# A change to a kernel

A Trainium2 kernel in Tile. Each change is traced through the code before it is run; then its result is given, and at the end why.

## The inputs

From the reference program:

~~~python
D_MODEL = 1024
BATCH = 1
SEQ = 256
DEPTH = 2
N_A_LAYERS = DEPTH // 2
N_B_LAYERS = DEPTH - N_A_LAYERS
DN_ALPHA = (2.0 * DEPTH) ** 0.25
DN_BETA = (8.0 * DEPTH) ** -0.25
LN_EPS = 1e-5
HEAD_NORM_EPS = 1e-6
MIX_WIDTH = D_MODEL
MEM_LEN = 256
MEM_HEADS = 4
MEM_HEAD_DIM = D_MODEL // 16
MEM_WIDTH = MEM_HEADS * MEM_HEAD_DIM
GLA_HEADS = 4
GLA_DV = (MIX_WIDTH - MEM_WIDTH) // GLA_HEADS
GLA_DK = GLA_DV // 2
GLA_GATE_RANK = 16
GLA_TAU = 16.0
GLA_CHUNK = 64
GLA_QK_WIDTH = GLA_HEADS * GLA_DK
GLA_V_WIDTH = GLA_HEADS * GLA_DV
DIL_PAIRS = ((128, 1), (512, 4), (2048, 16))
DIL_GROUPS = len(DIL_PAIRS)
DIL_SLOTS = 6
DIL_HEAD_DIM = (MIX_WIDTH - MEM_WIDTH) // DIL_SLOTS
DIL_BLOCK = 128
DIL_Q_WIDTH = DIL_GROUPS * DIL_SLOTS * DIL_HEAD_DIM
DIL_KV_WIDTH = DIL_SLOTS * DIL_HEAD_DIM
PEER_N_KEYS = 128
PEER_EXPERTS = PEER_N_KEYS * PEER_N_KEYS
PEER_HEADS = 8
PEER_TOPK = 16
PEER_QDIM = 256
PEER_HALF = PEER_QDIM // 2
PEER_TOKEN_BLOCK = 128
A_IN_WIDTH = A_M1
def setup_inputs(seed: int = 0) -> dict:
    key = jax.random.key(seed)
    ks = jax.random.split(key, 20)
    n = jax.random.normal
    D = D_MODEL
    return {
        'x': n(ks[0], (BATCH, SEQ, D), jnp.float32),
        'mem': n(ks[1], (BATCH, MEM_LEN, D), jnp.float32),
        'a_w_in': n(ks[2], (N_A_LAYERS, D, A_IN_WIDTH), jnp.float32) * D ** -0.5,
        'a_w_gate2': n(ks[3], (N_A_LAYERS, GLA_GATE_RANK, GLA_QK_WIDTH), jnp.float32) * GLA_GATE_RANK ** -0.5,
        'a_b_gate': 0.02 * n(ks[4], (N_A_LAYERS, GLA_QK_WIDTH), jnp.float32),
        'a_norm_g': 1.0 + 0.02 * n(ks[5], (N_A_LAYERS, GLA_V_WIDTH), jnp.float32),
        'b_w_in': n(ks[6], (N_B_LAYERS, D, B_IN_WIDTH), jnp.float32) * D ** -0.5,
        'shared_w_kv': n(ks[7], (D, 2 * DIL_KV_WIDTH), jnp.float32) * D ** -0.5,
        'w_mem_kv': n(ks[8], (DEPTH, D, 2 * MEM_WIDTH), jnp.float32) * D ** -0.5,
        'w_out': n(ks[9], (DEPTH, MIX_WIDTH, D), jnp.float32) * (MIX_WIDTH ** -0.5 * DN_BETA),
        'ln_mix_g': 1.0 + 0.02 * n(ks[10], (DEPTH, D), jnp.float32),
        'ln_mix_b': 0.02 * n(ks[11], (DEPTH, D), jnp.float32),
        'ln_ffn_g': 1.0 + 0.02 * n(ks[12], (DEPTH, D), jnp.float32),
        'ln_ffn_b': 0.02 * n(ks[13], (DEPTH, D), jnp.float32),
        'peer_w_q': n(ks[14], (DEPTH, D, PEER_HEADS * PEER_QDIM), jnp.float32) * D ** -0.5,
        'peer_sub_keys': n(ks[15], (DEPTH, 2, PEER_N_KEYS, PEER_HALF), jnp.float32) * PEER_HALF ** -0.5,
        'peer_u': n(ks[16], (DEPTH, PEER_EXPERTS, D), jnp.float32) * D ** -0.5,
        'peer_v': n(ks[17], (DEPTH, PEER_EXPERTS, D), jnp.float32) * (DN_BETA * PEER_HEADS ** -0.5),
    }
def setup_inputs(seed=0):
    import zlib
    import numpy as np
    out = dict(_drawn_inputs(seed))
    spreads = {}
    factors = {'a_b_gate': 8.0, 'a_norm_g': 22.514, 'mem': 2.753}
    for name, (base, spread) in spreads.items():
        noise = np.random.default_rng([zlib.crc32(name.encode()), seed]).standard_normal(out[name].shape)
        drawn = base * np.exp(spread * noise) if base else spread * noise
        out[name] = jnp.asarray(drawn.astype(out[name].dtype))
    for name, factor in factors.items():
        out[name] = (out[name] * factor).astype(out[name].dtype)
    return out
~~~

## The kernel

This version passes the check below. Parts that the changes do not touch are left out, as marked.

~~~python
import math
from contextlib import ExitStack
import concourse.bass as bass
import concourse.tile as tile
from concourse import mybir
from concourse.masks import make_identity
from concourse._compat import with_exitstack
F32 = mybir.dt.float32
F32R = mybir.dt.float32r
F16 = mybir.dt.float16
I32 = mybir.dt.int32
U32 = mybir.dt.uint32
AF = mybir.ActivationFunctionType
ALU = mybir.AluOpType
AX = mybir.AxisListType
PSUM = bass.MemoryType.PSUM
P = 128
D = 1024
T = 256
NT = 2
NC = 8
ALPHA = 4.0 ** 0.25
LN_EPS = 1e-5
HEAD_EPS = 1e-6
G_HEADS, G_DK, G_DV, G_RANK, G_CHUNK = 4, 96, 192, 16, 64
A_Q, A_K, A_V, A_R, A_G, A_M = 0, 384, 768, 1536, 2304, 2320
SLOTS = 6
HEADS, TOPK, KEYS = 8, 16, 128
CH = 32
RAW, SPL = 3, 4
LOAD, SPLIT = 2, 3
LATE = 3
MS, GA, DE = 1, 1, 4
BETW = 2
ABUF = 3
GSC = 2048.0
EARLY = 32
GHW = (1.14, 0.6, 0.6, 0.6)
class Trunk:
    def __init__(self, ctx, tc, args, out):
        self.ctx, self.tc, self.nc = ctx, tc, tc.nc
        self.a, self.out = args, out
        self.ev = []
        self.nw2 = self.nsplit = 0
        self.cons = ctx.enter_context(tc.tile_pool(name="cons", bufs=1))
        self.st = ctx.enter_context(tc.tile_pool(name="st", bufs=2))
        self.ps = ctx.enter_context(tc.tile_pool(name="ps", bufs=4, space=PSUM))
        self.dr = ctx.enter_context(tc.tile_pool(name="dr", bufs=1, space=bass.MemoryType.DRAM))
        self.pa = ctx.enter_context(tc.tile_pool(name="pa", bufs=1, space=PSUM))
    def do(self, f, *a):
        self.ev.append(("do", f, a, False, 0.0))
    def fill(self, weight, f, *a):
        self.ev.append(("do", f, a, True, weight))
    def free(self, k):
        self.ev.append(("free", k))
    def block(self, kind, src, use, part=0):
        self.ev.append(("blk", kind, src, use, part))
    def take(self):
        e, self.ev = self.ev, []
        return e
    @staticmethod
    def merge(main, side):
        whole = sum(e[4] for e in side)
        res, k, got = [], 0, 0.0
        for i, e in enumerate(main):
            res.append(e)
            while k < len(side) and got + side[k][4] / 2 <= (i + 1) * whole / len(main):
                got += side[k][4]
                res.append(side[k])
                k += 1
        return res + side[k:]
    @staticmethod
    def weave(main, plan):
        res, n = [], -1
        for e in main:
            res.append(e)
            if e[0] == "blk":
                n += 1
                for at, steps in plan:
                    if at == n:
                        res += steps
        return res
    def step(self, f, *a):
        return [("do", f, a, False, 0.0)]
    def drive(self, ev):
        blocks = [e for e in ev if e[0] == "blk"]
# ... lines 87 to 91 left out
        raw, done = {}, {}
        at = loaded = split = 0
        def load(upto):
            nonlocal loaded
            while loaded < min(len(loads), upto):
                raw[loaded] = self.load(loads[loaded][1], loads[loaded][2])
                loaded += 1
# ... lines 99 to 104 left out
        def splits(upto):
            nonlocal split
            while split < min(len(blocks), upto, caps[0] if caps else upto):
                load(unit[split] + 1)
                done[split] = self.split(*blocks[split][1:3], raw[unit[split]], blocks[split][4])
                split += 1
# ... lines 111 to 138 left out
    def load(self, kind, src):
        nc = self.nc
        r = self.st.tile([P, 2 * D], F32, name="raw", tag="raw", bufs=RAW)
# ... lines 142 to 151 left out
        if kind == "vp":
            for i in range(4):
                nc.sync.dma_start(
                    out=r[32 * i:32 * i + 32].rearrange("p (c n) -> p c n", c=NC),
                    in_=src[256 * i:256 * i + 256].rearrange("(c q) n -> q c n", q=32))
            return r
        n = src.shape[1]
        r = r[:, :NC * n]
        nc.sync.dma_start(out=r.rearrange("p (c n) -> p c n", n=n), in_=src.rearrange("(c p) n -> p c n", p=P))
        return r
    def split(self, kind, src, r, part):
        nc = self.nc
# ... lines 164 to 170 left out
        self.nsplit += 1
        lo = (nc.vector if vector else nc.gpsimd).tensor_tensor
        if kind[0] == "u":
            l = self.st.tile([P, 8, 4, 32], F32R, name="ul", tag="sl", bufs=SPL)
            h = self.st.tile([P, 8, 4, 32], F32R, name="uh", tag="sh", bufs=SPL)
            t = self.st.tile([P, 8, 4, 32], F32, name="ut", tag="ut", bufs=2)
            nc.vector.transpose(t, r.rearrange("p (j c q) -> p c j q", j=4, c=NC))
            nc.scalar.activation(h, t, AF.Copy)
            lo(l, t, h, ALU.subtract)
            return h.rearrange("p c j q -> p c (j q)"), l.rearrange("p c j q -> p c (j q)")
        h = self.st.tile([P, D], F32R, name="vh", tag="sh", bufs=SPL)
        l = self.st.tile([P, D], F32R, name="vl", tag="sl", bufs=SPL)
        if cols:
            h, l = (x[:, :NC * n].rearrange("p (c n) -> p c n", c=NC) for x in (h, l))
        nc.scalar.activation(h, r, AF.Copy)
        lo(l, r, h, ALU.subtract)
        return h, l
    def mm3(self, out, sh, sl, mh, ml, start, stop, skip=False):
        mm = self.nc.tensor.matmul
        mm(out, lhsT=sh, rhs=mh, start=start, stop=False, skip_group_check=skip)
        mm(out, lhsT=sh, rhs=ml, start=False, stop=False, skip_group_check=skip)
        mm(out, lhsT=sl, rhs=mh, start=False, stop=stop, skip_group_check=skip)
    def w(self, shape=None, name="w"):
        return self.ps.tile(shape or [P, 512], F32, name=name, tag="w", bufs=4)
    def w2(self, shape=None, name="w2"):
        if "acc" in self.s:
            return self.w(shape, name)
        self.nw2 = (self.nw2 + 1) % 4
        return self.pa.tile(shape or [P, 512], F32, name=name, tag="acc%d%d" % divmod(self.nw2, 2), bufs=1)
    def proj_t(self, x, src, kind="vc", evac=None, part=0, late=False):
        def use(wh, wl):
            xh, xl = x()
            ps = self.w(name="pt")[:wh.shape[2], :T]
            for c in range(NC):
                self.mm3(ps, wh[:, c], wl[:, c], xh[:, c], xl[:, c], c == 0, c == NC - 1)
            return lambda: evac(ps) if late else (evac(ps), None)[1]
        self.block(kind, src, use, part)
    def proj_n(self, x, src, evac):
        hold = {}
        def use(part, wh, wl):
# ... lines 211 to 213 left out
            for t in range(NT):
                if part == 0:
                    hold[t] = self.w(name="pn")
                for c in range(4):
                    k = 4 * part + c
                    self.mm3(hold[t][:, :256], xh[:, k, P * t:P * t + P], xl[:, k, P * t:P * t + P],
                             wh[:, c], wl[:, c], k == 0, k == NC - 1)
            if part:
                return lambda: ([evac(t, hold[t][:, :256]) for t in range(NT)], None)[1]
        for part in range(2):
            self.block("vn", src, lambda h, l, part=part: use(part, h, l), part)
    def consts(self):
        nc, c = self.nc, self.cons
        self.ident = c.tile([P, P], F32, name="ident")
        make_identity(nc, self.ident)
        self.places = c.tile([P, TOPK, TOPK], F16, name="places")
        nc.gpsimd.iota(self.places, pattern=[[1, TOPK], [0, TOPK]], base=0, channel_multiplier=0,
                       allow_small_or_imprecise_dtypes=True)
        self.eps_ln = c.tile([P, 1], F32, name="eps_ln")
        nc.vector.memset(self.eps_ln, LN_EPS)
        self.eps_hd = c.tile([P, 1], F32, name="eps_hd")
        nc.vector.memset(self.eps_hd, HEAD_EPS)
        self.keysT = c.tile([P, 2, P], F32, name="keysT")
        self.kmT = c.tile([P, 2, T], F32, name="kmT")
        self.vm = c.tile([P, NT, 256], F32, name="vm")
        self.spill = [self.dr.tile([T, D], F32, name=f"spill{i}") for i in range(3)]
    def root(self, s, v, scale, eps):
        n = v.shape[1]
        self.nc.scalar.activation(s[:, n:2 * n], v, AF.Sqrt, bias=eps, scale=scale)
    def newton(self, out, s, v, scale, eps):
        nc, n = self.nc, v.shape[1]
        ve, t, y = (s[:, n * k:n * k + n] for k in range(3))
        nc.vector.tensor_scalar(ve, v, scale, eps, op0=ALU.mult, op1=ALU.add)
        nc.vector.reciprocal(y, t)
        if n == 1:
            nc.vector.scalar_tensor_tensor(t, y, ve, y, op0=ALU.mult, op1=ALU.mult)
        else:
            nc.vector.tensor_tensor(t, y, y, ALU.mult)
            nc.vector.tensor_tensor(t, t, ve, ALU.mult)
        nc.vector.tensor_scalar(t, t, -0.5, 1.5, op0=ALU.mult, op1=ALU.add)
        nc.vector.tensor_tensor(out, y, t, ALU.mult)
    def pair(self, pool, tag):
        return (pool.tile([P, NC, T], F32R, name=tag + "h", tag=tag + "h", bufs=1),
                pool.tile([P, NC, T], F32R, name=tag + "l", tag=tag + "l", bufs=1))
    def transposed(self, dst, src, t):
        nc = self.nc
        h, l = dst
        ts = slice(P * t, P * t + P)
        for c in range(0, NC, 4):
            ps = self.w2([P, 4, P], name="tp")
            for k in range(4):
                nc.tensor.transpose(ps[:, k], src[:, P * (c + k):P * (c + k + 1)], self.ident)
            nc.scalar.activation(h[:, c:c + 4, ts], ps, AF.Copy)
            nc.vector.tensor_tensor(l[:, c:c + 4, ts], ps, h[:, c:c + 4, ts], ALU.subtract)
    def ln_load(self, g, b, n, tag):
        nc, s = self.nc, self.s
        if n == 0:
            r = s["ln"] = s["x"]
            s["squares"] = s["vv"].rearrange("p t d -> p (t d)")[:, :D]
        else:
            r = s["ln"] = self.pl.tile([P, 7, D], F32, name="rows", tag=tag, bufs=3 if tag == "big" else 1)
            s["squares"] = r[:, 6]
            for t in range(NT):
                nc.sync.dma_start(out=r[:, 2 + t], in_=self.spill[n - 1][P * t:P * t + P])
        nc.sync.dma_start(out=r[:, 0], in_=g.unsqueeze(0).to_broadcast([P, D]))
        nc.sync.dma_start(out=r[:, 1], in_=b.unsqueeze(0).to_broadcast([P, D]))
    def ln_parts(self, n, t):
        v = D if n == 1 else 256 * (2 if t == 0 else 3)
        return slice(0, v), slice(v, D)
    def ln_sums(self, n, t):
        nc, s = self.nc, self.s
        r = s["ln"]
        x, y = r[:, 2 + t], r[:, 4 + t]
        mv = s["mv", t] = self.cons.tile([P, 8], F32, name="mv", tag="mv", bufs=2)
        nm = mv[:, 2:3]
        for k in range(2):
            z = x[:, 512 * k:512 * k + 512]
            nc.vector.scalar_tensor_tensor(z, z, ALPHA, s["acc"][t][k], op0=ALU.mult, op1=ALU.add,
                                           accum_out=mv[:, k:k + 1])
        nc.vector.tensor_scalar(nm, mv[:, 0:1], mv[:, 1:2], -1.0 / D, op0=ALU.add, op1=ALU.mult)
        nc.scalar.activation(s["squares"], x, AF.Square, bias=nm, accum_out=mv[:, 3:4])
        self.root(mv[:, 5:8], mv[:, 3:4], 1.0 / D, self.eps_ln)
        v = self.ln_parts(n, t)[0]
        nc.vector.scalar_tensor_tensor(y[:, v], x[:, v], nm, r[:, 0, v], op0=ALU.add, op1=ALU.mult)
    def ln_side(self, n, t):
        nc, r, nm = self.nc, self.s["ln"], self.s["mv", t][:, 2:3]
        x, y, w = r[:, 2 + t], r[:, 4 + t], self.ln_parts(n, t)[1]
        nc.scalar.activation(y[:, w], x[:, w], AF.Identity, bias=nm)
        nc.gpsimd.tensor_tensor(y[:, w], y[:, w], r[:, 0, w], ALU.mult)
    def ln_root(self, n, t):
        nc, mv = self.nc, self.s["mv", t]
        rs = mv[:, 4:5]
        self.newton(rs, mv[:, 5:8], mv[:, 3:4], 1.0 / D, LN_EPS)
        y, w = self.s["ln"][:, 4 + t], self.ln_parts(n, t)[1]
        if n != 1:
            nc.scalar.activation(y[:, w], y[:, w], AF.Copy, scale=rs)
    def ln_norm(self, n, t):
# ... lines 311 to 314 left out
        if n % 2:
            if n != 1:
                nc.gpsimd.tensor_tensor(x[:, w], y[:, w], b[:, w], ALU.add)
            for p in [slice(0, 512), slice(512, v.stop)] if n == 3 and t else [v]:
                nc.vector.scalar_tensor_tensor(x[:, p], y[:, p], rs, b[:, p], op0=ALU.mult, op1=ALU.add)
            return
        x = x.rearrange("p (c i q) -> p i c q", c=8, q=32)
        for k in range(4):
            yk, bk = (a[:, 256 * k:256 * k + 256].rearrange("p (c q) -> p c q", q=32) for a in (y, b))
            if 256 * k < v.stop:
                nc.vector.scalar_tensor_tensor(x[:, k], yk, rs, bk, op0=ALU.mult, op1=ALU.add)
            else:
                nc.gpsimd.tensor_tensor(x[:, k], yk, bk, ALU.add)
    def ln_turn(self, n, t):
        r = self.s["ln"]
        if t == 0:
            self.xT = self.pair(self.cons, "xT")
        self.transposed(self.xT, r[:, 2 + t], t)
    def ln_out(self, n, t):
        nc, r = self.nc, self.s["ln"]
        y = r[:, 2 + t]
        if n % 2 == 0:
            y = r[:, 4 + t]
            nc.scalar.activation(y.rearrange("p (i c q) -> p c i q", c=8, q=32),
                                 r[:, 2 + t].rearrange("p (c i q) -> p c i q", c=8, q=32), AF.Copy)
        for w in ([slice(0, 512), slice(512, D)] if n == 3 and t else [slice(0, D)]):
            nc.sync.dma_start(out=(self.out[0] if n == 3 else self.spill[n])[P * t:P * t + P, w], in_=y[:, w])
    def finish(self, n, between=None):
        self.do(self.ln_sums, n, 0)
        if n != 1:
# ... lines 345 to 369 left out
    def acc(self):
        return [[self.pa.tile([P, 512], F32, name=f"acc{t}{k}", tag=f"acc{t}{k}", bufs=1)
                 for k in range(2)] for t in range(NT)]
    def row_blocks(self, lhs, src, i, n, part=0, kind="v"):
        mm = self.nc.tensor.matmul
        first, last = i == 0, i == n - 1
        def tile(ah, al, vh, vl, t):
            acc = self.s["acc"][t]
            steps = [(a, v, k, st, sp)
                     for a, v, st, sp in ((ah, vh, first, False), (ah, vl, False, False), (al, vh, False, last))
                     for k in range(2)]
            if last:
                steps.sort(key=lambda e: e[2])
            for a, v, k, st, sp in steps:
                mm(acc[k], lhsT=a[:, P * t:P * t + P], rhs=v[:, 512 * k:512 * k + 512], start=st, stop=sp)
        def use(vh, vl):
            ah, al = lhs()
            tile(ah, al, vh, vl, 0)
            if i == n - LATE:
                one = self.cons.tile([P, 1], F32, name="one", tag="one", bufs=1)
                self.nc.scalar.activation(one, self.eps_ln, AF.Sqrt)
            if i < n - LATE:
                tile(ah, al, vh, vl, 1)
            else:
                self.s.setdefault("late", []).append(lambda: tile(ah, al, vh, vl, 1))
        self.block(kind, src, use, part)
    def mem_start(self, x, pair):
        s = self.s
        s["memT"] = pair
        for t in range(NT):
            self.transposed(pair, x[:, t], t)
    def mem_kv(self, l):
        nc, s = self.nc, self.s
        W = self.a["w_mem_kv"][l]
        for j in range(2):
            self.proj_t(lambda: s["memT"], W[:, :256], kind="vq", part=j,
                        evac=lambda ps, j=j: nc.scalar.activation(self.kmT[:, j], ps, AF.Copy))
        self.proj_n(lambda: s["memT"], W[:, 256:512],
                    lambda t, ps: nc.scalar.activation(self.vm[:, t], ps, AF.Copy))
    def mem_q(self, W):
        nc, s = self.nc, self.s
        def evac(j, ps):
            if j == 0:
                s["qmT"] = self.pl.tile([P, 2, T], F32, name="qmT")
            nc.scalar.activation(s["qmT"][:, j], ps, AF.Copy)
        for j in range(2):
            self.proj_t(lambda: self.xT, W, kind="vq", part=j, evac=lambda ps, j=j: evac(j, ps))
    def mem_attn(self, at):
        nc, s = self.nc, self.s
        def softmax(h):
# ... lines 420 to 423 left out
            for t in range(NT):
                nc.tensor.matmul(sc[:, t], lhsT=s["qmT"][b:b + 64, j, P * t:P * t + P],
                                 rhs=self.kmT[b:b + 64, j], start=True, stop=True)
            mx = pl.tile([P, 3, NT], F32, name="mmx", tag="mmx", bufs=2)
            nc.vector.tensor_reduce(mx[:, 0], sc, AX.X, ALU.max, negate=True)
            nc.vector.tensor_scalar(mx[:, 0], mx[:, 0], 0.125, None, op0=ALU.mult)
            p = pl.tile([P, NT, T], F32, name="mp", tag="mp", bufs=4)
            for t in range(NT):
                nc.scalar.activation(p[:, t], sc[:, t], AF.Exp, bias=mx[:, 0, t:t + 1], scale=0.125,
                                     accum_out=mx[:, 1, t:t + 1])
            nc.vector.reciprocal(mx[:, 2], mx[:, 1])
            for t in range(NT):
                nc.vector.tensor_scalar(p[:, t], p[:, t], mx[:, 2, t:t + 1], None, op0=ALU.mult)
            s["mp", h] = p
        def turn(h):
            p = s.pop(("mp", h))
            pt = self.w2([P, NT, T], name="mpt")
            for m in range(NT):
                for t in range(NT):
                    nc.tensor.transpose(pt[:, m, P * t:P * t + P], p[:, t, P * m:P * m + P], self.ident)
            pT = s["mpT", h] = self.pl.tile([P, NT, T], F32, name="mpT", tag="mpT", bufs=2)
            nc.scalar.activation(pT, pt, AF.Copy)
        def mix(j):
            po = self.w2(name="mo")
            for h in (2 * j, 2 * j + 1):
                pT = s.pop(("mpT", h))
                b = 64 * (h % 2)
                for m in range(NT):
                    nc.tensor.matmul(po[b:b + 64, :T], lhsT=self.vm[:, m, 64 * h:64 * h + 64], rhs=pT[:, m],
                                     start=m == 0, stop=m == 1)
            self.to_cat(6 + j, po[:, :T])
        return ([(at + h, self.step(softmax, h)) for h in range(4)]
                + [(at + 4, self.step(turn, 0) + self.step(turn, 1)), (at + 5, self.step(mix, 0)),
                   (at + 6, self.step(turn, 2) + self.step(turn, 3)), (at + 7, self.step(mix, 1))])
    def cat(self):
        s = self.s
        if "catT" not in s:
            s["catT"] = self.pair(self.pl, "mcT")
        return s["catT"]
    def to_cat(self, c, src):
        nc = self.nc
        h, l = self.cat()
        nc.scalar.activation(h[:, c], src, AF.Copy)
        nc.vector.tensor_tensor(l[:, c], src, h[:, c], ALU.subtract)
    def keys(self, l):
        nc = self.nc
        sk = self.pl.tile([P, 2, P], F32, name="sk")
        nc.sync.dma_start(out=sk, in_=self.a["peer_sub_keys"][l].rearrange("p n e -> n p e"))
        ps = self.w2([P, 2, P], name="kt")
        for p in range(2):
            nc.tensor.transpose(ps[:, p], sk[:, p], self.ident)
        nc.scalar.activation(self.keysT, ps, AF.Copy)
    def w_out(self, l):
        s, a = self.s, self.a
        def start():
            s["acc"] = self.acc()
            self.ln_load(a["ln_mix_g"][l], a["ln_mix_b"][l], 2 * l, "rows")
        self.do(start)
        for i, c in enumerate((6, 7, 0, 1, 2, 3, 4, 5)):
            self.row_blocks(lambda c=c: (s["catT"][0][:, c], s["catT"][1][:, c]),
                            a["w_out"][l, P * (c - i % 2):P * (c - i % 2) + 2 * P], i, NC, i % 2)
    def layer_a(self):
        nc, s, a = self.nc, self.s, self.a
        W = a["a_w_in"][0]
        xT = lambda: self.xT
        H = G_HEADS
        def start():
            pl = self.pl
            r = s["x"] = pl.tile([P, 6, D], F32, name="rows")
# ... lines 493 to 496 left out
            s["w2"] = pl.tile([G_RANK, 384], F32, name="w2")
            nc.sync.dma_start(out=s["w2"], in_=a["a_w_gate2"][0])
            s["bg"] = pl.tile([1, 384], F32, name="bg")
            nc.sync.dma_start(out=s["bg"], in_=a["a_b_gate"])
            s["one"] = pl.tile([1, P], F32, name="one")
            nc.vector.memset(s["one"], 1.0)
            tri = s["tri"] = pl.tile([P, P], F32, name="tri")
# ... lines 504 to 510 left out
            s["gT"] = pl.tile([G_RANK, T], F32, name="gT")
            s["cum"] = pl.tile([G_DK, H, T], F32, name="cum")
            for n in ("ep", "em", "ee"):
                s[n] = pl.tile([G_DK, H, T], F32, name=n)
            s["ken"] = pl.tile([P, NT, H, G_DK], F32, name="ken")
            s["vv"] = pl.tile([P, NT, 768], F32, name="vv")
            s["rr"] = pl.tile([P, NT, 768], F32, name="rr")
            s["o"] = pl.tile([P, NT, 768], F32, name="o")
            s["at"] = pl.tile([P, NT, H, P], F32, name="at")
            s["S"] = pl.tile([G_DK, H, 3, G_DV], F32, name="S")
            s["L"] = pl.tile([P, NT, 384], F32, name="L")
            s["ng"] = pl.tile([P, 768], F32, name="ng")
        self.do(start)
        def more():
            for t in range(NT):
                nc.sync.dma_start(out=s["x"][:, 4 + t], in_=a["mem"][0, P * t:P * t + P])
        def norm_g():
            nc.sync.dma_start(out=s["ng"], in_=a["a_norm_g"][0].unsqueeze(0).to_broadcast([P, 768]))
        self.proj_t(xT, W[:, A_G:A_G + G_RANK], evac=lambda ps: nc.scalar.activation(s["gT"], ps, AF.Copy))
        def gate():
            e = self.pl.tile([P, NT, 384], F32, name="lse")
            ps = [self.w2(name="gp")[:, :384] for t in range(NT)]
            for t in range(NT):
                nc.tensor.matmul(ps[t], lhsT=s["gT"][:, P * t:P * t + P], rhs=s["w2"], start=True, stop=False)
                nc.tensor.matmul(ps[t], lhsT=s["one"], rhs=s["bg"], start=False, stop=True)
                nc.scalar.activation(e[:, t], ps[t], AF.Abs)
            nc.scalar.activation(e, e, AF.Exp, scale=-1.0)
            nc.scalar.activation(e, e, AF.Ln, bias=1.0)
            for t in range(NT):
                nc.vector.scalar_tensor_tensor(s["L"][:, t], ps[t], 0.0, e[:, t], op0=ALU.min, op1=ALU.subtract)
        def decay():
# ... lines 542 to 557 left out
            dec = s["dec"] = self.pl.tile([G_DK, 4 * H], F32, name="dec")
            nc.vector.tensor_copy(dec.unsqueeze(2),
                                  s["ep"].rearrange("p h (n c) -> p (h n) c", c=G_CHUNK)[:, :, G_CHUNK - 1:])
        def qk(h, ps, is_q):
            if is_q:
                nc.vector.scalar_tensor_tensor(s["ep"][:, h], ps, G_DK ** -0.5, s["ep"][:, h],
                                               op0=ALU.mult, op1=ALU.mult)
            else:
                nc.vector.tensor_tensor(s["ee"][:, h], ps, s["ee"][:, h], ALU.mult)
                nc.vector.tensor_tensor(s["em"][:, h], ps, s["em"][:, h], ALU.mult)
# ... lines 568 to 577 left out
        def attn(t):
            ps = self.w2([P, H, P], name="ga")
            for h in range(H):
                nc.tensor.matmul(ps[:, h], lhsT=s["em"][:, h, P * t:P * t + P],
                                 rhs=s["ep"][:, h, P * t:P * t + P], start=True, stop=True)
            nc.gpsimd.memset(s["at"][:, t], 0.0)
            for h in range(H):
                nc.vector.copy_predicated(s["at"][:, t, h], s["tri"].bitcast(U32), ps[:, h])
        def ken(t):
            ps = self.w2(name="kn")[:, :384].rearrange("p (h k) -> p h k", h=H)
            for h in range(H):
                nc.tensor.transpose(ps[:, h], s["ee"][:, h, P * t:P * t + P], self.ident[:G_DK, :G_DK])
            nc.scalar.activation(s["ken"][:, t], ps, AF.Copy)
# ... lines 591 to 607 left out
        def outs(t, h2):
# ... lines 609 to 611 left out
                nc.tensor.matmul(ps[:, k], lhsT=s["at"][:, t, h], rhs=s["vv"][:, t, G_DV * h:G_DV * h + G_DV],
                                 start=True, stop=False, skip_group_check=True)
# ... lines 614 to 620 left out
            ss = self.pl.tile([P, 5, 2], F32, name="ss", tag="ss", bufs=2)
# ... lines 622 to 630 left out
        def mixT(c):
            ps = self.w2(name="mx")
            for t in range(NT):
                nc.tensor.transpose(ps[:, P * t:P * t + P], s["o"][:, t, P * c:P * c + P], self.ident)
            self.to_cat(c, ps[:, :T])
        def silu(t, ps, j):
            r = s["rr"][:, t, 256 * j:256 * j + 256]
            nc.scalar.activation(r, ps, AF.Silu)
            nc.gpsimd.tensor_tensor(r, r, s["ng"][:, 256 * j:256 * j + 256], ALU.mult)
# ... lines 640 to 653 left out
    def layer_b(self):
        nc, s, a = self.nc, self.s, self.a
        W, KV = a["b_w_in"][0], a["shared_w_kv"]
        xT = lambda: self.xT
        def masks(t):
            pl, n = self.pl, P * (t + 1)
            m = s["mask", t] = pl.tile([P, 3, n], F32, name=f"mask{t}")
            d = pl.tile([P, T], I32, name="mi", tag="mi", bufs=2)[:, :n]
            nc.gpsimd.iota(d, pattern=[[-1, n]], base=P * t, channel_multiplier=1)
            nc.gpsimd.memset(m[:, 0], 0.0)
            nc.gpsimd.affine_select(out=m[:, 0], in_=m[:, 0], pattern=[[1, n]],
                                    compare_op=ALU.is_ge, fill=-1e30, base=P - P * t, channel_multiplier=-1)
            for g, dil in ((1, 4), (2, 16)):
                r = pl.tile([P, T], I32, name="mr", tag="mr", bufs=2)[:, :n]
                nc.vector.tensor_scalar(r, d, dil - 1, None, op0=ALU.bitwise_and)
                nc.vector.tensor_scalar(m[:, g], r, 0, -1e30, op0=ALU.not_equal, op1=ALU.mult)
        def causal(t):
            m, n = s["mask", t], P * (t + 1)
            for g in range(3):
                nc.gpsimd.affine_select(out=m[:, g], in_=m[:, g], pattern=[[-1, n]],
                                        compare_op=ALU.is_ge, fill=-1e30, base=P * t, channel_multiplier=1)
        def start():
            pl = self.pl
            s["kT"] = pl.tile([P, SLOTS, T], F32, name="kT")
            s["vv"] = pl.tile([P, NT, 768], F32, name="vv")
# ... lines 679 to 686 left out
        def q_evac(j, g, ps):
            if g == 0:
                s["q", j] = self.pl.tile([P, 3, T], F32, name="qs", tag="qs", bufs=3)
            nc.scalar.activation(s["q", j][:, g], ps, AF.Copy)
        def scores(j, t):
# ... lines 692 to 702 left out
            sm = pl.tile([P, 3, T], F32, name="sm", tag="sm", bufs=2)
            sm = sm.rearrange("p g s -> p (g s)")[:, :3 * n].rearrange("p (g s) -> p g s", g=3)
            mx = pl.tile([P, 6], F32, name="dmx", tag="dmx", bufs=3)
            for i, (ps, g0, g1) in enumerate(groups):
                for g in range(g0, g1):
                    nc.tensor.matmul(ps[:, g - g0, :n], lhsT=q[:, g, P * t:P * t + P], rhs=s["kT"][:, j, :n],
                                     start=True, stop=True)
                nc.vector.tensor_tensor_reduce(
                    out=sm[:, g0:g1], in0=ps, in1=s["mask", t][:, g0:g1], scale=1.0, scalar=-3e38,
                    op0=ALU.add, op1=ALU.max, accum_out=mx[:, i:i + 1])
            if t:
                nc.vector.tensor_tensor(mx[:, 0:1], mx[:, 0:1], mx[:, 1:2], ALU.max)
            scale = P ** -0.5
            nc.vector.tensor_scalar(mx[:, 2:3], mx[:, 0:1], -scale, None, op0=ALU.mult)
            nc.scalar.activation(sm, sm, AF.Exp, bias=mx[:, 2:3], scale=scale, accum_out=mx[:, 3:4])
            nc.vector.reciprocal(mx[:, 4:5], mx[:, 3:4])
            nc.vector.tensor_tensor(sm[:, 0], sm[:, 0], sm[:, 1], ALU.add)
            nc.vector.tensor_tensor(sm[:, 0], sm[:, 0], sm[:, 2], ALU.add)
            nc.vector.tensor_scalar(sm[:, 0], sm[:, 0], mx[:, 4:5], None, op0=ALU.mult)
            s["p", j, t] = sm[:, 0]
        def turn(j):
            ps = self.w2([P, 3, P], name="dt")
            p0, p1 = s.pop(("p", j, 0)), s.pop(("p", j, 1))
            nc.tensor.transpose(ps[:, 0], p0, self.ident)
            for k in range(2):
                nc.tensor.transpose(ps[:, 1 + k], p1[:, P * k:P * k + P], self.ident)
            pT = s["pT", j] = self.pl.tile([P, 3, P], F32, name="dpT", tag="dpT", bufs=2)
            nc.scalar.activation(pT, ps, AF.Copy)
        def mix(j):
            pT = s.pop(("pT", j))
            po = self.w2(name="do")
            v = lambda k: s["vv"][:, k, P * j:P * j + P]
            nc.tensor.matmul(po[:, 0:P], lhsT=v(0), rhs=pT[:, 0], start=True, stop=True)
            nc.tensor.matmul(po[:, P:T], lhsT=v(0), rhs=pT[:, 1], start=True, stop=False)
            nc.tensor.matmul(po[:, P:T], lhsT=v(1), rhs=pT[:, 2], start=False, stop=True)
            self.to_cat(j, po[:, :T])
        for j in range(SLOTS):
# ... lines 740 to 750 left out
        ev = self.weave(self.take(), plan)
        self.finish(2)
        return ev + self.take()
    def peer(self, l):
        nc, s, a = self.nc, self.s, self.a
        U, V = a["peer_u"][l], a["peer_v"][l]
        Wq = a["peer_w_q"][l]
        def start():
            pl = self.pl
            big = pl.tile([P, CH * T], F32, name="scr", tag="big", bufs=3)
            s["sc"] = big[:, :4096].rearrange("p (t k n) -> p t k n", t=NT, k=16)
            s["cand"] = big[:, 4096:6144].rearrange("p (h i) -> p h i", h=HEADS)
            s["look"] = big[:, :1024].bitcast(F16).rearrange("p (h i k) -> p h i k", h=HEADS, i=TOPK)
            s["idx"] = big[:, 4096:6144].bitcast(F16).rearrange("p (a h i k) -> p a h i k", a=2, h=HEADS, i=TOPK)
            s["kept"] = big[:, :32 * EARLY].rearrange("p (a t) -> p a t", a=32)
            s["gates"] = pl.tile([P, 4, T], F16, name="gates")
            s["io"] = pl.tile([P, P, 4], F16, name="io")
            nc.gpsimd.iota(s["io"], pattern=[[1, P], [0, 4]], base=0, channel_multiplier=0,
                           allow_small_or_imprecise_dtypes=True)
            ra = big[:, 6144:7168].rearrange("p (a b) -> p a b", a=4)
            rb = big[:, 7168:7936].rearrange("p (a b) -> p a b", a=6)
            v16 = lambda x: x.rearrange("p (k i) -> p k i", i=16)
            s["r"] = {"tv": v16(ra[:, 0]), "ti": v16(ra[:, 1]).bitcast(U32), "tf": v16(ra[:, 2]),
                      "ij": ra[:, 3].rearrange("p (a h k) -> p a h k", a=2, h=8).bitcast(U32),
                      "bv": v16(rb[:, 0]), "bj": v16(rb[:, 1]).bitcast(U32),
                      "w": rb[:, 2:5].rearrange("p a (h k) -> p a h k", h=8),
                      "at": big[:, 7936:8064].bitcast(F16).rearrange("p (a h k) -> p a h k", a=2, h=HEADS),
                      "n": rb[:, 5, 0:16].rearrange("p (a h) -> p a h", a=2)}
        self.do(start)
        def q_evac(k, ps):
            qT = self.pl.tile([P, T], F32, name="qT", tag="ah", bufs=ABUF)
            nc.scalar.activation(qT, ps, AF.Copy)
            def late():
                sp = self.w([P, NT, P], name="sp")
                for t in range(NT):
                    nc.tensor.matmul(sp[:, t], lhsT=qT[:, P * t:P * t + P], rhs=self.keysT[:, k % 2],
                                     start=True, stop=True)
                nc.scalar.activation(s["sc"][:, :, k], sp, AF.Copy)
            return late
        for k in range(2 * HEADS):
            j = P * (k // 2 * 2)
            self.proj_t(lambda: self.xT, Wq[:, j:j + 2 * P], kind="vp",
                        evac=lambda ps, k=k: q_evac(k, ps), part=k % 2, late=True)
        e_q = self.take()
        def top(group, n):
            for vals, idx, x in group:
                if n == 2:
                    nc.vector.match_replace(x, vals[:, 0:8], x, -3e38)
                    continue
                o = slice(8, 16) if n > 2 else slice(0, 8)
                if n in (0, 3):
                    nc.vector.max(vals[:, o], x)
                else:
                    nc.vector.max_index(idx[:, o], vals[:, o], x)
        def route1(t, k, n):
            r = s["r"]
            top([(r["tv"][:, j], r["ti"][:, j], s["sc"][:, t, j]) for j in (k, k + 1)], n)
        def route2(t):
            r = s["r"]
            nc.vector.tensor_copy(r["tf"], r["ti"])
            tv = r["tv"].rearrange("p (h a) i -> p h a i", a=2)
            c = s["cand"].rearrange("p h (i j) -> p h i j", i=16)
            nc.vector.tensor_tensor(c, tv[:, :, 0].unsqueeze(3).to_broadcast([P, 8, 16, 16]),
                                    tv[:, :, 1].unsqueeze(2).to_broadcast([P, 8, 16, 16]), ALU.add)
        def route3(t, h, n):
            r = s["r"]
            top([(r["bv"][:, j], r["bj"][:, j], s["cand"][:, j]) for j in (h, h + 1)], n)
        def route4(t):
            r = s["r"]
            w, bv, ij = r["w"], r["bv"], r["ij"]
            nc.vector.tensor_tensor(w[:, 0], bv, bv[:, :, 0:1].to_broadcast([P, 8, 16]), ALU.subtract)
            nc.scalar.activation(w[:, 0], w[:, 0], AF.Exp)
            nc.vector.tensor_scalar(ij[:, 0], r["bj"], 4, None, op0=ALU.logical_shift_right)
            nc.vector.tensor_scalar(ij[:, 1], r["bj"], 15, None, op0=ALU.bitwise_and)
            nc.vector.tensor_copy(r["at"], ij)
        def spread(p, h):
            tf = s["r"]["tf"].rearrange("p (h a) i -> p h a i", a=2)
            nc.scalar.activation(s["idx"][:, p, h:h + 4], tf[:, h:h + 4, p].unsqueeze(3).to_broadcast([P, 4, 16, 16]),
                                 AF.Copy)
        def route5(t, p, k):
            r = s["r"]
            look = s["look"]
            if k == 0:
                nc.vector.tensor_tensor(look, r["at"][:, p].unsqueeze(2).to_broadcast([P, 8, 16, 16]),
                                        self.places[:, None].to_broadcast([P, 8, 16, 16]), ALU.is_equal)
            elif k == 1:
                nc.vector.tensor_tensor(look, look, s["idx"][:, p], ALU.mult)
            else:
                for n in (8, 4, 2):
                    nc.vector.tensor_tensor(look[:, :, :n], look[:, :, :n], look[:, :, n:2 * n], ALU.add)
                nc.vector.tensor_tensor(r["w"][:, 1 + p], look[:, :, 0], look[:, :, 1], ALU.add)
        def route6(t):
            r = s["r"]
            w, n = r["w"], r["n"]
            nc.vector.tensor_reduce(n[:, 0], w[:, 0], AX.X, ALU.add)
            nc.vector.reciprocal(n[:, 1], n[:, 0])
            nc.vector.tensor_tensor(w[:, 0], w[:, 0], n[:, 1].unsqueeze(2).to_broadcast([P, 8, 16]), ALU.mult)
        def route7(t):
            w = s["r"]["w"]
            ps = self.w([P, 3, P], name="rt")
            for k in range(3):
                nc.tensor.transpose(ps[:, k], w[:, k].rearrange("p a b -> p (a b)"), self.ident)
            g = s["gates"][:, :, P * t:P * t + P]
            nc.scalar.activation(g[:, 0], ps[:, 0], AF.Copy, scale=GSC)
            nc.vector.scalar_tensor_tensor(g[:, 1], ps[:, 0], GSC, g[:, 0], op0=ALU.mult, op1=ALU.subtract)
            nc.scalar.activation(g[:, 2:4], ps[:, 1:3], AF.Copy)
        for t in range(NT):
            for k in range(0, 16, 2):
                for n in range(5):
                    self.fill(0.42, route1, t, k, n)
            self.fill(2.4, route2, t)
            for h in range(0, 8, 2):
                for n in range(5):
                    self.fill(0.7, route3, t, h, n)
            self.fill(0.6, route4, t)
            for p in range(2):
                for h in (0, 4):
                    self.fill(0.5, spread, p, h)
                for k in range(3):
# ... lines 870 to 873 left out
        def h_use(i, uh, ul):
            c, k = divmod(i, CH)
            if k == 0:
                s["gh", c] = self.pl.tile([P, CH, T], F32, name=f"gh{c}", tag="big", bufs=3)
# ... lines 878 to 880 left out
            xh, xl = self.xT
            for d in range(NC):
                self.mm3(ps, uh[:, d], ul[:, d], xh[:, d], xl[:, d], d == 0, d == NC - 1)
            if i % 2:
                hp = s["hp"]
                return lambda: (nc.scalar.activation(s["gh", c][:, k - 1:k + 1], hp, AF.Gelu), None)[1]
        e_h = []
        for c in range(4):
            for k in range(CH):
                i = CH * c + k
                j = P * (i // 2 * 2)
                self.block("ud" if c == 3 and i % 2 else "u", U[j:j + 2 * P], lambda h, l2, i=i: h_use(i, h, l2), i % 2)
            e_h.append(self.take())
        GT, GS = 16, 8
        def g_hot(half, t0, k):
            g = s["gates"][:, :, t0:t0 + GT].rearrange("p k (u t) -> p k u t", t=4)
            io = s["io"][:, None, :, :]
            n4 = GT // 4
            def of(k, n):
                return g[:, k].unsqueeze(2).to_broadcast([P, n4, n, 4])
            if k == 0:
                ob = self.pl.tile([P, n4, P, 4], F16, name="ob", tag="ob", bufs=2)
                nc.vector.tensor_tensor(ob, of(3, P), io.to_broadcast([P, n4, P, 4]), ALU.is_equal)
                s["hot", half, t0] = ob, self.pl.tile([P, 2, n4, 64, 4], F16, name="oa", tag="oa", bufs=2)
                return
            oa = s["hot", half, t0][1]
            if k == 1:
                nc.vector.tensor_tensor(oa[:, 0], of(2, 64), io[:, :, 64 * half:64 * half + 64].to_broadcast(
                    [P, n4, 64, 4]), ALU.is_equal)
            else:
                nc.vector.tensor_tensor(oa[:, 3 - k], of(3 - k, 64), oa[:, 0], ALU.mult)
        def g_sum(half, t0):
            a, b = t0 // GT * GT, t0 % GT // 4
            ob, oa = s["hot", half, a]
            ps = self.w([P, GS, 64], name="gg")
            for k in range(GS):
                u, v = b + k // 4, k % 4
                for j in range(2):
                    nc.tensor.matmul(ps[:, k], lhsT=ob[:, u, :, v], rhs=oa[:, j, u, :, v], start=j == 0, stop=j == 1)
            s["gg", half, t0] = ps
        def g_mul(half, t0):
            ps = s.pop(("gg", half, t0))
            for c in range(2):
                g = ps[:, :, 32 * c:32 * c + 32].rearrange("p t a -> p a t")
                if c and half == 0 and t0 < EARLY:
                    nc.scalar.activation(s["kept"][:, :, t0:t0 + GS], g, AF.Copy)
                    continue
                gh = s["gh", 2 * half + c][:, :, t0:t0 + GS]
                nc.vector.tensor_tensor(gh, gh, g, ALU.mult)
        def g_kept():
            gh = s["gh", 1][:, :, :EARLY]
            nc.vector.tensor_tensor(gh, gh, s["kept"], ALU.mult)
        e_g = []
        for half in range(2):
            hot = [(half, t0, k) for t0 in range(0, T, GT) for k in range(4)]
            def heat(n):
                for _ in range(min(n, len(hot))):
                    self.fill(GHW[hot[0][2]], g_hot, *hot.pop(0))
            def mul(t0):
                self.fill(0.34 if half == 0 and t0 < EARLY else 0.67, g_mul, half, t0)
            heat(4)
            for t0 in range(0, T, GT):
                heat(2)
                self.fill(0.0, lambda half=half, t0=t0: [g_sum(half, t) for t in range(t0, t0 + GT, GS)])
                if half == 0 and t0 == EARLY:
                    e_g.append(self.take())
                mul(t0)
                heat(2)
                mul(t0 + GS)
            e_g.append(self.take())
        def a_split(i):
            c, k = divmod(i, CH)
            if i == 0:
                s["acc"] = self.acc()
            if l == 0 and i == 3 * CH + 5:
                self.mem_start(*s.pop("mem"))
            if l == 0 and i == 3 * CH + 2:
                x = self.st.tile([P, 2 * D], F32, name="memx", tag="raw", bufs=RAW)
                x = x.rearrange("p (t d) -> p t d", t=NT)
                nc.sync.dma_start(out=x, in_=a["mem"][0].rearrange("(t p) d -> p t d", p=P))
                pair = self.pl.tile([P, 2, NC, T], F32R, name="memT1", tag="big", bufs=3)
                s["mem"] = x, (pair[:, 0], pair[:, 1])
            if i == 3 * CH:
                self.ln_load(a["ln_ffn_g"][l], a["ln_ffn_b"][l], 2 * l + 1, "big")
            g = s["gh", c][:, k]
            h = self.pl.tile([P, T], F32R, name="ah", tag="ah", bufs=ABUF)
            lo = self.pl.tile([P, T], F32R, name="al", tag="al", bufs=ABUF)
            nc.scalar.activation(h, g, AF.Copy, scale=1.0 / GSC)
            nc.vector.scalar_tensor_tensor(lo, g, 1.0 / GSC, h, op0=ALU.mult, op1=ALU.subtract)
            s["a", i] = (h, lo)
        e_v = []
        for c in range(4):
            for k in range(CH):
                i = CH * c + k
                if k == 0:
                    self.fill(0.3, a_split, i)
                if k + 1 < CH:
                    self.fill(0.3, a_split, i + 1)
                j = P * (i // 2 * 2)
                self.row_blocks(lambda i=i: s.pop(("a", i)), V[j:j + 2 * P], i, 128, i % 2,
                                "vd" if c != 1 and i % 2 else "v")
            e_v.append(self.take())
# ... lines 983 to 986 left out
        ev += e_v[2] + e_v[3]
        self.finish(2 * l + 1, (lambda: self.mem_kv(1)) if l == 0 else None)
        return ev + self.take()
    def phase(self, name, ev):
        hold = {}
        def enter():
            hold["cm"] = self.tc.tile_pool(name=name, bufs=1, reuse_waits="tile")
            self.pl = hold["cm"].__enter__()
        def leave():
            hold["cm"].__exit__(None, None, None)
            self.s.clear()
        return [("do", enter, (), False, 0.0)] + ev + [("do", leave, (), False, 0.0)]
    def build(self):
        self.s = {}
        ev = [("do", self.consts, (), False, 0.0)]
        for p in ("a", "p0", "b", "p1"):
            if p == "a":
                ev += self.phase("pha", self.layer_a())
            elif p == "b":
                ev += self.phase("phb", self.layer_b())
            else:
                ev += self.phase(p, self.peer(int(p[1])))
        with self.tc.manual_schedule():
            self.drive(ev)
@with_exitstack
def trunk(ctx: ExitStack, tc: tile.TileContext, out: bass.AP, **args):
    Trunk(ctx, tc, args, out).build()
_INS = ['x', 'mem', 'a_w_in', 'a_w_gate2', 'a_b_gate', 'a_norm_g', 'b_w_in', 'shared_w_kv', 'w_mem_kv', 'w_out',
        'ln_mix_g', 'ln_mix_b', 'ln_ffn_g', 'ln_ffn_b', 'peer_w_q', 'peer_sub_keys', 'peer_u', 'peer_v']
_OUTS = [((1, 256, 1024), 'float32')]
def kernel(**inputs):
# ... lines 1018 to 1024 left out
    for name in _INS:
        a = _np.ascontiguousarray(inputs[name])
        arrays[f"in_{name}_dram"] = a
        args[name] = nc.dram_tensor(f"in_{name}_dram", a.shape, _mybir.dt.from_np(a.dtype),
                                    kind="ExternalInput").ap()
    for i, (shape, dtype) in enumerate(_OUTS):
        dt = _mybir.dt.from_np(_np.dtype(dtype))
        args["out"] = nc.dram_tensor(f"out_{i}_dram", shape, dt, kind="ExternalOutput").ap()
# ... lines 1033 to 1035 left out
    got = tuple(r.results[0][f"out_{i}_dram"] for i in range(len(_OUTS)))
    return got[0]
~~~

## The check

Each version is built for the chip and then run in the instruction-level simulator with its race detector on. The run must end, and the outputs must be finite and agree with the reference within bounds. A version can fail by a data race, a semaphore race, a deadlock, NaN or inf, wrong values, a read of memory that it has not written, or a refusal by the build. The simulator fills memory that was never written with NaN and refuses most reads of bytes that still belong to an earlier tile. Tile gives a tile its slot at its first write; tiles of one tag take their slots in the order in which the code first writes them, while other ready work may be reordered; a deadlock over slots is found when the kernel is built.

## Change 1, to the kernel above

~~~diff
--- before.py
+++ after.py
@@ -35,7 +35,7 @@
 ABUF = 3
 GSC = 2048.0
 EARLY = 32
-GHW = (1.14, 0.6, 0.6, 0.6)
+GHW = (0.75, 0.75, 0.75, 0.75)
 class Trunk:
     def __init__(self, ctx, tc, args, out):
         self.ctx, self.tc, self.nc = ctx, tc, tc.nc
@@ -763,9 +763,9 @@
             s["look"] = big[:, :1024].bitcast(F16).rearrange("p (h i k) -> p h i k", h=HEADS, i=TOPK)
             s["idx"] = big[:, 4096:6144].bitcast(F16).rearrange("p (a h i k) -> p a h i k", a=2, h=HEADS, i=TOPK)
             s["kept"] = big[:, :32 * EARLY].rearrange("p (a t) -> p a t", a=32)
-            s["gates"] = pl.tile([P, 4, T], F16, name="gates")
-            s["io"] = pl.tile([P, P, 4], F16, name="io")
-            nc.gpsimd.iota(s["io"], pattern=[[1, P], [0, 4]], base=0, channel_multiplier=0,
+            s["gates"] = pl.tile([P, 4, T], F32, name="gates")
+            s["io"] = pl.tile([P, P], F16, name="io")
+            nc.gpsimd.iota(s["io"], pattern=[[1, P]], base=0, channel_multiplier=0,
                            allow_small_or_imprecise_dtypes=True)
             ra = big[:, 6144:7168].rearrange("p (a b) -> p a b", a=4)
             rb = big[:, 7168:7936].rearrange("p (a b) -> p a b", a=6)
@@ -851,7 +851,9 @@
             for k in range(3):
                 nc.tensor.transpose(ps[:, k], w[:, k].rearrange("p a b -> p (a b)"), self.ident)
             g = s["gates"][:, :, P * t:P * t + P]
-            nc.scalar.activation(g[:, 0], ps[:, 0], AF.Copy, scale=GSC)
+            hi = self.pl.tile([P, P], F16, name="ghi", tag="ah", bufs=ABUF)
+            nc.scalar.activation(hi, ps[:, 0], AF.Copy, scale=GSC)
+            nc.scalar.activation(g[:, 0], hi, AF.Copy)
             nc.vector.scalar_tensor_tensor(g[:, 1], ps[:, 0], GSC, g[:, 0], op0=ALU.mult, op1=ALU.subtract)
             nc.scalar.activation(g[:, 2:4], ps[:, 1:3], AF.Copy)
         for t in range(NT):
@@ -893,30 +895,24 @@
             e_h.append(self.take())
         GT, GS = 16, 8
         def g_hot(half, t0, k):
-            g = s["gates"][:, :, t0:t0 + GT].rearrange("p k (u t) -> p k u t", t=4)
-            io = s["io"][:, None, :, :]
-            n4 = GT // 4
-            def of(k, n):
-                return g[:, k].unsqueeze(2).to_broadcast([P, n4, n, 4])
+            g, io = s["gates"], s["io"]
             if k == 0:
-                ob = self.pl.tile([P, n4, P, 4], F16, name="ob", tag="ob", bufs=2)
-                nc.vector.tensor_tensor(ob, of(3, P), io.to_broadcast([P, n4, P, 4]), ALU.is_equal)
-                s["hot", half, t0] = ob, self.pl.tile([P, 2, n4, 64, 4], F16, name="oa", tag="oa", bufs=2)
-                return
-            oa = s["hot", half, t0][1]
-            if k == 1:
-                nc.vector.tensor_tensor(oa[:, 0], of(2, 64), io[:, :, 64 * half:64 * half + 64].to_broadcast(
-                    [P, n4, 64, 4]), ALU.is_equal)
-            else:
-                nc.vector.tensor_tensor(oa[:, 3 - k], of(3 - k, 64), oa[:, 0], ALU.mult)
+                s["hot", half, t0] = (self.pl.tile([P, GT, P], F16, name="ob", tag="ob", bufs=2),
+                                      self.pl.tile([P, GT, 2, 64], F16, name="oa", tag="oa", bufs=2))
+            ob, oa = s["hot", half, t0]
+            for i in range(GT // 4 * k, GT // 4 * (k + 1)):
+                t = t0 + i
+                nc.vector.tensor_scalar(ob[:, i], io, g[:, 3, t:t + 1], None, op0=ALU.is_equal)
+                for j in range(2):
+                    nc.vector.tensor_scalar(oa[:, i, j], io[:, 64 * half:64 * half + 64], g[:, 2, t:t + 1],
+                                            g[:, j, t:t + 1], op0=ALU.is_equal, op1=ALU.mult)
         def g_sum(half, t0):
-            a, b = t0 // GT * GT, t0 % GT // 4
+            a, b = t0 // GT * GT, t0 % GT
             ob, oa = s["hot", half, a]
             ps = self.w([P, GS, 64], name="gg")
             for k in range(GS):
-                u, v = b + k // 4, k % 4
                 for j in range(2):
-                    nc.tensor.matmul(ps[:, k], lhsT=ob[:, u, :, v], rhs=oa[:, j, u, :, v], start=j == 0, stop=j == 1)
+                    nc.tensor.matmul(ps[:, k], lhsT=ob[:, b + k], rhs=oa[:, b + k, j], start=j == 0, stop=j == 1)
             s["gg", half, t0] = ps
         def g_mul(half, t0):
             ps = s.pop(("gg", half, t0))
@@ -964,7 +960,7 @@
                 self.ln_load(a["ln_ffn_g"][l], a["ln_ffn_b"][l], 2 * l + 1, "big")
             g = s["gh", c][:, k]
             h = self.pl.tile([P, T], F32R, name="ah", tag="ah", bufs=ABUF)
-            lo = self.pl.tile([P, T], F32R, name="al", tag="al", bufs=ABUF)
+            lo = self.pl.tile([P, T], F32R, name="al", tag="al", bufs=ABUF - 1)
             nc.scalar.activation(h, g, AF.Copy, scale=1.0 / GSC)
             nc.vector.scalar_tensor_tensor(lo, g, 1.0 / GSC, h, op0=ALU.mult, op1=ALU.subtract)
             s["a", i] = (h, lo)
~~~

### Trace

1. The diff, hunk by hunk.
   - `GHW` becomes four equal weights. Only `fill` weights for `merge` change.
   - `start` in `peer`: `gates` goes from F16 to F32 at `[P, 4, T]`, and `io` goes from `[P, P, 4]` to `[P, P]` F16 with its iota pattern cut to `[[1, P]]`.
   - `route7`: a new F16 tile `ghi` `[P, P]` in tag `"ah"` with `bufs=ABUF`, plus one more ScalarE copy from it into `g[:, 0]`.
   - `g_hot` and `g_sum`: `ob` becomes `[P, GT, P]` and `oa` becomes `[P, GT, 2, 64]`. The broadcast `tensor_tensor` ops become `tensor_scalar` per token, with pointer scalars from `gates`. The matmul indices follow.
   - `a_split`: tag `"al"` goes from `bufs=ABUF` (3) to `bufs=ABUF - 1` (2). Tag `"ah"` stays at 3.

2. Space. `gates` goes from 4·256·2 = 2048 to 4096 bytes per partition. `io` goes from 1024 to 256. `al` loses one slot of 256·4 = 1024. `ob` was 4·128·4·2 = 4096 and is 16·128·2 = 4096; `oa` stays at 4096. `ghi` needs 256 bytes in a slot already sized by 1024-byte tiles. The net growth is 256 bytes, and the full total cannot be formed because lines are left out. Nothing printed points to an overflow.

3. `GHW` weights. `heat` indexes `GHW[hot[0][2]]` with k in 0..3, all present. Sums are 2.94 before and 3.0 after, so `merge` moves steps slightly. Order within the side list is kept, so `g_hot` stays ahead of its `g_sum`.

4. `route7`. `ps[:, 0]` is PSUM, and ScalarE may read it. `hi` gets F16 of 2048·gate; gates are at most 1, so at most 2048, which is finite in F16. `g[:, 0]` then holds that rounded value in F32. The next line computes `ps·GSC - g[:, 0]`, the residual, so the high/low pair keeps its meaning. Its only PSUM tensor input is `ps[:, 0]`, the other being in SBUF, so the limit of one PSUM tensor input per VectorE instruction holds. Does `ghi` jam tag `"ah"`? Its accessors are two consecutive activations, so it is released directly. Earlier `"ah"` tiles are the `qT` tiles of `q_evac`, whose readers are in `late` of the query blocks, traced before `route7`. Later ones come from `a_split`. That suspicion closes on the two-line lifetime.

5. `g_hot`, index coverage. With GT = 16, k = 0 covers i = 0..3, k = 1 covers 4..7, and k = 3 covers 12..15. All 16 tokens of `ob` and both halves `j` of `oa` are written. `ob[:, i]` is `[P, 128]` from `io` `[P, 128]`; `oa[:, i, j]` is `[P, 64]` from `io[:, 64*half:64*half+64]`. The scalars `g[:, 3, t:t+1]`, `g[:, 2, t:t+1]` and `g[:, j, t:t+1]` are F32 `[P, 1]`, and the two in one instruction share a dtype, as the Trainium skill's page on DVE scalar operands requires. `route7` writes planes 0 and 1 separately and planes 2 and 3 together, for both t. The last trip, t0 = 240, k = 3, reads t = 252..255, which lies inside T. VectorE reads only SBUF here.

6. `g_sum`. For t0 = 8, `a` = 0 and `b` = 8, so k = 0..7 reads tokens 8..15. For t0 = 248, `a` = 240 and `b` = 8. `lhsT` `[P, 128]` F16 and `rhs` `[P, 64]` F16 give `ps[:, k]` `[P, 64]` F32; `ps` is 8·64·4 = 2048 bytes, one bank. Each group of two closes before the next opens. Are the hot tiles complete at the sum? `heat(4)` fills t0 = 0. Inside each iteration `heat(2)` starts the next window, and the second `heat(2)` completes it before its own sum. At most two windows are live, matching `bufs=2`. Values agree too: one-hot times high and low parts, as before.

7. Tag `"al"` with two slots. Can the steady state live with two? `e_v` issues `a_split(i + 1)` before block i. At the middle trip i = 60, `al` 60 and `al` 61 are live. Then `a_split(62)` is issued after block 60, which has run `tile(..., 0)` and, since 60 < 125, also `tile(..., 1)`. The slot of 60 frees once those matmuls end, and they depend on nothing later. At chunk edges `a_split` of k = 0 is a separate `fill` and needs one slot, again after the preceding block. The steady state holds.

8. The end of the row-block chain. `use` has
   `if i < n - LATE: tile(ah, al, vh, vl, 1)` and otherwise `self.s.setdefault("late", []).append(lambda: tile(ah, al, vh, vl, 1))`.
   With n = 128 and `LATE = 3`, blocks 125, 126 and 127 are deferred for t = 1. Each lambda holds its `al` and reads it as `lhsT` through the entry `(al, vh, False, last)` of `tile`.
   Order of issue: `a_split(126)`, block 125 (t = 0 only), `a_split(127)`, block 126 (t = 0 only), block 127 (t = 0 only), then `finish`. Three `al` tiles, 125, 126 and 127, therefore have pending readers together. `ah` has three slots; `al` now has two.

9. Does something drain `late` earlier? The list gets its first entry only in block 125. The consumer lies in lines left out, probably in `finish`. The printed part shows `finish` called after `ev += e_v[2] + e_v[3]`, and its first event is `self.do(self.ln_sums, n, 0)`. `ln_sums(n, 0)` reads the finished `acc[0]`, which needs block 127. No printed event between block 125 and block 127 drains `late`, and `drive` is partly left out.

10. The cycle, followed through. `al` 125 has slot A or B, and `al` 126 the other. The first write of `al` 127 is `nc.vector.scalar_tensor_tensor(lo, g, 1.0 / GSC, h, ...)` in `a_split(127)`. It waits for `al` 125 to be released, that is, for the last reader: the deferred t = 1 matmuls of 125. Those are traced after block 127's t = 0 matmuls, which read `al` 127 as `lhsT`. Matmuls start and complete in program order on TensorE, and the whole kernel is built under `manual_schedule()`, so the deferred matmuls stand behind the one that needs `al` 127. Under `manual_schedule()` VectorE keeps its written order too, so `ln_sums` cannot pass the blocked write either. Each waits for the other.

11. Would reordering break it? Lifting the deferred 125 matmuls ahead of block 127 would, but the printed code asks for manual order, and the source of those instructions is traced later. `w_out` has the same `LATE` path with n = 8, but its operands come from `catT`, not from `"al"`, so it is unaffected. The first meeting is in phase `p0`.

12. Weighing. The layout rewrite of the one-hot work and the F32 gates hold up in shape, dtype and value. The reduced `"al"` ring is the fault: three live tiles in two slots at the end of the value chain, with the release behind the consumer. The forecast is a deadlock over slots, found when the kernel is built, before any numeric comparison. The remaining doubt is the unseen drain of `late`.

Verdict before the run: it deadlocks (chance of passing: 5 in 100).

### Result

The version deadlocked.

~~~text
DeadlockException: Deadlock detected!
Tile vh_12273 (needed by I-12275, InstActivation from kernel.py::185) is waiting for a slot of tag 'sh' of pool 'st' (bufs=4); all of that tag's slots are held by vh_12193, vh_12213, vh_12235, vh_12255.
Tile raw_12398 (needed by I-12399, InstDMACopy from kernel.py::160) is waiting for a slot of tag 'raw' (without tag= or offset=, a tile's tag is its name) of pool 'st' (bufs=3); all of that tag's slots are held by raw_12233, raw_12271, raw_12337.
Tile al_12268 (needed by I-12270, InstTensorScalarPtr from kernel.py::965) is waiting for a slot of tag 'al' (without tag= or offset=, a tile's tag is its name) of pool 'p0' (bufs=2); all of that tag's slots are held by al_12230, al_12252.
If the tiles on a line above must be live at the same time, raise bufs= for their tag or give some of them another tag.
  line 1029, in kernel: with _tile.TileContext(nc) as tc:
~~~

## Trying a fix

Steps 8 to 10 found it: `al_12230` and `al_12252` are blocks 125 and 126, and `al_12268`, line 965, is block 127's. The `sh` and `raw` waits likely follow. Block 127 needs a third slot; tag `ob`, idle by then, supplies one without adding space.

~~~diff
--- before.py
+++ after.py
@@ -961,5 +961,5 @@
             g = s["gh", c][:, k]
             h = self.pl.tile([P, T], F32R, name="ah", tag="ah", bufs=ABUF)
-            lo = self.pl.tile([P, T], F32R, name="al", tag="al", bufs=ABUF - 1)
+            lo = self.pl.tile([P, T], F32R, name="al", tag="ob" if i == 4 * CH - 1 else "al", bufs=ABUF - 1)
             nc.scalar.activation(h, g, AF.Copy, scale=1.0 / GSC)
             nc.vector.scalar_tensor_tensor(lo, g, 1.0 / GSC, h, op0=ALU.mult, op1=ALU.subtract)
~~~

Blocks 125 and 126 keep the two `al` slots, while 127 uses 1024 bytes of a 4096-byte `ob` slot. The last `g_sum` must precede the finished `gh` chunk 3, so `ob` is free. A third `al` slot would add 1024 bytes, and the printed tiles already sum close to 208 KiB. The new risk is one ring serving two uses; the left-out merge should not reverse them. Once the build ends, the one-hot rewrite meets its first numeric test. Chance of passing: 88 in 100.

The patched version passed the check.

The run confirms that one more slot for block 127 ends the deadlock, and that the one-hot rewrite agrees with the reference; the patched version was not run on a chip. The patch cures the fault for the check, with `al` still at two slots of its own. It ties the last `lo` tile to the `ob` ring, idle by then. `bufs=ABUF` would supply the slot at 1024 bytes more; by a count of the printed tiles, the kernel's SBUF pools in phase `p0` would then hold 213408 bytes per partition, past about 208 KiB, so it might not fit.

## Why change 1 failed

At the first write of a tile, its tag needs one slot for that tile and one for each earlier tile whose last reader can only run after that write; here the deferral in `use` holds blocks 125 and 126, and block 127 makes the number 3, which is `LATE`. The rule comes from the code together with Tile's slot rule. Before the change `bufs=ABUF`, three slots for three deferred blocks, protected these lines.

On a chip. The build stops while the instructions are being ordered, so no program exists and nothing reaches a chip.

The trace in hindsight. The forecast was right. Steps 8 and 10 decided it, and they hold. Step 9 rested on left-out lines (`finish`, `drive`) for where `late` is drained; the two holders and one waiter that the message prints make an earlier drain unlikely. The pool it names confirms the first meeting in `p0` of step 11. The failing build stopped before any values were compared. The patched version keeps the one-hot rewrite and the F32 gates and passed, which bears out steps 4 to 6 as far as the check goes.

To carry over. When the slot count of a tag is cut, count the tiles whose last reader is deferred at the end of the chain, here `LATE` blocks, and not only those live in the middle trips.
